# A change to a kernel

A Trainium2 kernel in Tile for eight cores. Each change is traced through the code before it is run; then its result is given, and at the end why.

## The inputs

From the reference program:

~~~python
D_MODEL = 1024
BATCH = 1
SEQ = 1024
DEPTH = 1
D_HEAD = 64
A_WIDTH = D_MODEL // 4
B_HEADS = (D_MODEL // 2) // D_HEAD
B_WIDTH = B_HEADS * D_HEAD
C_WIDTH = D_MODEL // 4
D_MIX = A_WIDTH + B_WIDTH + C_WIDTH
SPLIT_SIZES = (A_WIDTH, A_WIDTH, A_WIDTH,
               B_WIDTH, B_WIDTH, B_WIDTH,
               C_WIDTH, C_WIDTH)
IN_COLS = sum(SPLIT_SIZES)
DILATED_BRANCHES = ((128, 1), (512, 4), (2048, 16))
BLK = 128
NUM_BUCKETS = 32
MAX_DISTANCE = 2048
SHORT_CONV = 3
CONFORMER_CONV = 31
FFN_CONV = 3
D_FF = ((8 * D_MODEL // 3 + 127) // 128) * 128
EPS = 1e-6
NEG = -1e30
kernel_name = 'hybrid_shortconv_dilatedattn_conformer_trunk'
_drawn_inputs = setup_float32
def setup_float32(seed: int = 0) -> dict:
    key = jax.random.key(0)
    ks = jax.random.split(key, 20)
    f32 = jnp.float32
    def nrm(k, shape, scale):
        return jax.random.normal(k, shape, f32) * scale
    return {
        'x': nrm(ks[0], (BATCH, SEQ, D_MODEL), 1.0),
        'norm_mix_g': 1.0 + nrm(ks[1], (DEPTH, D_MODEL), 0.02),
        'w_in': nrm(ks[2], (DEPTH, D_MODEL, IN_COLS), D_MODEL ** -0.5),
        'conv_a_w': nrm(ks[3], (DEPTH, SHORT_CONV, A_WIDTH), SHORT_CONV ** -0.5),
        'conv_c_w': nrm(ks[4], (DEPTH, CONFORMER_CONV, C_WIDTH), CONFORMER_CONV ** -0.5),
        'conv_c_b': nrm(ks[5], (DEPTH, C_WIDTH), 0.02),
        'ln_c_g': 1.0 + nrm(ks[6], (DEPTH, C_WIDTH), 0.02),
        'ln_c_b': nrm(ks[7], (DEPTH, C_WIDTH), 0.02),
        'out_norm_g': 1.0 + nrm(ks[8], (DEPTH, D_MIX), 0.02),
        'w_out': nrm(ks[9], (DEPTH, D_MIX, D_MODEL), D_MIX ** -0.5),
        'norm_ffn_g': 1.0 + nrm(ks[10], (DEPTH, D_MODEL), 0.02),
        'w_up': nrm(ks[11], (DEPTH, D_MODEL, 2 * D_FF), D_MODEL ** -0.5),
        'conv_f_w': nrm(ks[12], (DEPTH, FFN_CONV, 2 * D_FF), FFN_CONV ** -0.5),
        'w_down': nrm(ks[13], (DEPTH, D_FF, D_MODEL), D_FF ** -0.5),
        'rel_bias': nrm(ks[14], (NUM_BUCKETS, B_HEADS), 0.5),
        'final_g': 1.0 + nrm(ks[15], (D_MODEL,), 0.02),
    }
def setup_float32(seed=0):
    import zlib
    import numpy as np
    out = dict(_drawn_inputs(seed))
    spreads = {}
    factors = {'conv_c_b': 3.675,
     'ln_c_g': 5.919,
     'ln_c_b': 7.292,
     'out_norm_g': 3.947,
     'norm_ffn_g': 5.157,
     'final_g': 2.867}
    for name, (base, spread) in spreads.items():
        noise = np.random.default_rng([zlib.crc32(name.encode()), seed]).standard_normal(out[name].shape)
        drawn = base * np.exp(spread * noise) if base else spread * noise
        out[name] = __import__('jax').numpy.asarray(drawn.astype(out[name].dtype))
    for name, factor in factors.items():
        out[name] = (out[name] * factor).astype(out[name].dtype)
    return out
def setup_inputs():
    return {k: jnp.asarray(v).astype(jnp.bfloat16) for k, v in setup_float32(0).items()}
~~~

## The kernel

This version passes the check below. Parts that the changes do not touch are left out, as marked.

~~~python
import math
import ml_dtypes
import numpy as np
import concourse.bass as bass
import concourse.tile as tile
from concourse import mybir
BF = mybir.dt.bfloat16
F32 = mybir.dt.float32
AF = mybir.ActivationFunctionType
ALU = mybir.AluOpType
AX = mybir.AxisListType
NEG = -1e30
EPS = 1e-6
S = 1024
D = 1024
DFF = 2816
L1, L3 = 383, 255
def input_shard_spec():
    return {}
def _bucket(dist):
    d = np.maximum(dist, 1).astype(np.float32)
    large = 16 + (np.log(d / np.float32(16)) / np.float32(math.log(128.0)) * np.float32(16)).astype(np.int32)
    large = np.minimum(large, 31)
    return np.where(dist < 16, dist, large)
# ... lines 25 to 46 left out
    ident = np.eye(128, dtype=np.float32)
# ... lines 48 to 59 left out
def kernel(tc, ins, outs):
# ... lines 61 to 63 left out
    w_in = ins["w_in"][0].rearrange("(k p) n -> p k n", p=128)
# ... lines 65 to 75 left out
    scr = nc.dram_tensor("c_scr", [1, ohw], BF)
# ... lines 77 to 79 left out
    with ExitStack() as st:
# ... lines 81 to 84 left out
        early = early_cm.enter_context(tc.sbuf_pool(name="early", bufs=1))
        def PS(shape, dt=F32, name="ps"):
            return psum.tile(shape, dt, name=name, tag="ps")
        MS = mybir.EngineType
        ms1 = ExitStack()
        ms1.enter_context(tc.manual_schedule(engines={MS.PE, MS.Activation, MS.DVE, MS.Pool, MS.SP}))
        rb = pool.tile([33, 1], BF, name="rb")
        nc.vector.memset(rb[32:33, :], 1.0)
        xts = []
        xT = early.tile([128, 8, 32 + S], BF, name="xT")
        vec = early.tile([70, 128], BF, name="vec")
        vecb = early.tile([24, 128], BF, name="vecb")
        cfl = pool.tile([44, 3, 128], BF, name="cf")
        gb8 = early.tile([8, 64], BF, name="gb8")
        VO = {}
        rows = [0, 0]
        def vrow(eng, which, nm, src, n):
            t = (vec, vecb)[which]
            r = rows[which]
            eng.dma_start(out=t[r : r + n, :], in_=src)
            VO[nm] = (which, r)
            rows[which] += n
        wqkv = early.tile([128, 8, 192], BF, name="wqkv")
        oht = early.tile([33, ohw], BF, name="oht")
        idn = pool.tile([128, 384], BF, name="idn")
        cst = early.tile([128, 1548], BF, name="cst")
        nc.scalar.dma_start(out=oht[:], in_=oh_t[:, :])
        nc.scalar.dma_start(out=idn[:], in_=cst_t[:, 0:384])
        ident = idn[:, 0:128]
# ... lines 114 to 121 left out
        def load_x(i):
            xt = early.tile([128, D], BF, name="xt", tag="xt", bufs=8)
            nc.sync.dma_start(out=xt[:], in_=x[128 * i : 128 * i + 128, :])
            xts.append(xt)
        load_x(0)
        nc.sync.dma_start(out=rb[0:32, :], in_=ins["rel_bias"][:, bass.ds(pid, 1)])
        for i in range(1, 4):
            load_x(i)
        for j in range(3):
            nc.sync.dma_start(
                out=wqkv[:, :, 64 * j : 64 * j + 64],
                in_=w_in[:, :, bass.ds(pid * 64 + 768 + 512 * j, 64)],
            )
        for i in range(4, 8):
            load_x(i)
        hmask = pool.tile([128, 1], F32, name="hmask")
        nc.sync.dma_start(out=hmask[:], in_=hm_t[bass.ds(pid, 1), :].rearrange("a p -> p a"))
        Rr = early.tile([128, 32 + S], F32, name="Rr")
        ones = pool.tile([128, 4, 128], BF, name="ones")
# ... lines 141 to 144 left out
        one1 = pool.tile([128, 1], F32, name="one1")
        nc.vector.memset(one1[:], 1.0)
        nc.gpsimd.memset(xT[:, :, 0:32], 0.0)
        nc.gpsimd.memset(Rr[:, 0:32], 0.0)
        oT = [psacc.tile([128, 512], F32, name=f"oT{i}") for i in range(2)]
        def warm(n):
            for _ in range(n):
                nc.tensor.matmul(oT[0][:], lhsT=ones[:, 3, :], rhs=ones[:].rearrange("p a b -> p (a b)"), start=True, stop=True, skip_group_check=True)
        cmat = pool.tile([128, 2, 128], BF, name="cmat")
        nc.gpsimd.memset(cmat[:, 1, :], -1.0 / 256)
        mhalf = pool.tile([128, 4], F32, name="mhalf")
        nc.gpsimd.memset(mhalf[:], -0.5)
        warm(4)
        offs = np.cumsum([0] + [a.shape[1] for a in oh])
        nb = ohw // 128
        bp = PS([128, nb], name="bp")
        for b in range(nb):
            nc.tensor.matmul(bp[:, b : b + 1], lhsT=oht[:, 128 * b : 128 * b + 128], rhs=rb[:], start=True, stop=True)
        bvt = early.tile([128, nb], BF, name="bvt")
        nc.vector.tensor_copy(bvt[:], bp[:])
        bq = PS([nb, 128], BF, name="bq")
        nc.tensor.transpose(bq[:], bvt[:], ident)
        bvec = early.tile([nb, 128], BF, name="bvec")
        nc.vector.tensor_copy(bvec[:], bq[:])
        nc.gpsimd.dma_start(out=scr[:, :].rearrange("o (b p) -> (o b) p", p=128), in_=bvec[:])
        T12 = early.tile([128, 4, 256], BF, name="T12")
        T33 = early.tile([128, 2, 128], BF, name="T33")
        T1, TT1, T2, TT2 = (T12[:, i, :] for i in range(4))
        T3, TT3 = (T33[:, i, :] for i in range(2))
        w_c = early.tile([128, 8, 512], BF, name="w_c")
        w_a = early.tile([128, 8, 768], BF, name="w_a")
        for kk in range(2):
            nc.sync.dma_start(out=w_c[:, 4 * kk : 4 * kk + 4, :], in_=w_in[:, 4 * kk : 4 * kk + 4, 2304:2816])
            if kk == 0:
                nc.sync.dma_start(out=T12[:], in_=bass.AP(scr, 0, [[1, 128], [L1, 4], [1, 256]]))
                nc.sync.dma_start(out=T33[:], in_=bass.AP(scr, int(offs[4]), [[1, 128], [L3, 2], [1, 128]]))
        nc.sync.dma_start(out=cst[:], in_=cst_t[:, 384:1932])
        vrow(nc.sync, 1, "ca", ins["conv_a_w"][0].rearrange("j (h p) -> (j h) p", p=128), 6)
        vrow(nc.sync, 1, "cb", ins["conv_c_b"][0].rearrange("(h p) -> h p", p=128), 2)
        for kk in range(2):
            nc.sync.dma_start(out=w_a[:, 4 * kk : 4 * kk + 4, :], in_=w_in[:, 4 * kk : 4 * kk + 4, 0:768])
        vrow(nc.sync, 1, "lg", ins["ln_c_g"][0].rearrange("(h p) -> h p", p=128), 2)
        vrow(nc.sync, 1, "lb", ins["ln_c_b"][0].rearrange("(h p) -> h p", p=128), 2)
        nc.sync.dma_start(out=gb8[:], in_=ins["out_norm_g"][0, 256:768].rearrange("(h p) -> h p", p=64))
        dg = early.tile([128, 62, 128], BF, name="dg")
        P1 = early.tile([128, 8, 256], BF, name="P1")
        P2a = early.tile([128, 4, 256], BF, name="P2a")
        P2b = early.tile([128, 4, 128], BF, name="P2b")
        P3 = early.tile([128, 8, 128], BF, name="P3")
        qa = early.tile([65, S], BF, name="qa")
        ka = early.tile([65, S], BF, name="ka")
        vT = early.tile([64, S], BF, name="vT")
        dr = early.tile([65, 1024], BF, name="dr")
        num = early.tile([64, 1024], BF, name="num")
        Vb = []
        for b in range(3):
            vb = early.tile([128, 8, 128], BF, name=f"V{b}")
            nc.gpsimd.memset(vb[:, :, 64:128], 1.0)
            Vb.append(vb)
        nc.gpsimd.memset(ka[64:65, :], 1.0)
        woa = early.tile([128, 2, D], BF, name="woa")
        wob = early.tile([64, 8, D], BF, name="wob")
        woc = early.tile([128, 2, D], BF, name="woc")
        nc.sync.dma_start(out=wob[:], in_=w_out[256:768, :].rearrange("(k p) n -> p k n", p=64))
        vrow(nc.sync, 1, "goa", ins["out_norm_g"][0, 0:256].rearrange("(h p) -> h p", p=128), 2)
        vrow(nc.sync, 1, "goc", ins["out_norm_g"][0, 768:1024].rearrange("(h p) -> h p", p=128), 2)
        vrow(nc.sync, 1, "gf", ins["norm_ffn_g"][0].rearrange("(h p) -> h p", p=128), 8)
        nc.sync.dma_start(out=woa[:], in_=w_out[0:256, :].rearrange("(k p) n -> p k n", p=128))
        nc.sync.dma_start(out=woc[:], in_=w_out[768:1024, :].rearrange("(k p) n -> p k n", p=128))
        nc.sync.dma_start(out=cfl[:], in_=ins["conv_f_w"][0].rearrange("j (m p) -> m j p", p=128))
        wup01 = pool.tile([128, 2, 8, 2, 256], BF, name="wup01", tag="gather")
        wup = []
        def load_wup(t, c):
            for hf in range(2):
                o = hf * DFF + 256 * c
                nc.sync.dma_start(out=t[:, :, hf, :], in_=w_up[:, :, o : o + 256])
            wup.append(t)
        for c in range(2):
            load_wup(wup01[:, c], c)
        vecT = [pool.tile([128, 70], F32, name="vecT"), pool.tile([128, 24], F32, name="vecTb")]
        def vtrans(which):
            n = rows[which]
            vps = PS([128, n], BF, name="vps")
            nc.tensor.transpose(vps[:], (vec, vecb)[which][0:n, :], ident[0:n, 0:n])
            nc.vector.tensor_copy(vecT[which][:, 0:n], vps[:])
        def V(nm, i=0):
            w, r = VO[nm]
            return vecT[w][:, r + i : r + i + 1]
        ss = pool.tile([128, 8], F32, name="ss")
        rs = pool.tile([128, 8], F32, name="rs")
        rsb = pool.tile([128, 2, 8], BF, name="rsb")
        junk = early.tile([128, D], BF, name="junk")
        def xtile(i):
            tp = PS([128, 8, 128], BF, name="tp")
            for k in range(8):
                nc.tensor.transpose(tp[:, k, :], xts[i][:, 128 * k : 128 * k + 128], ident)
            nc.scalar.activation(junk[:], xts[i][:], AF.Square, accum_out=ss[:, i : i + 1])
            nc.vector.tensor_copy(xT[:, :, 32 + 128 * i : 160 + 128 * i], tp[:])
        def rstd(n):
            g = slice(4 * n, 4 * n + 4)
            nc.gpsimd.tensor_scalar(rs[:, g], ss[:, g], 1.0 / D, EPS, op0=ALU.mult, op1=ALU.add)
            nc.gpsimd.tensor_tensor(rs[:, g], rs[:, g], mhalf[:], op=ALU.pow)
            nc.gpsimd.tensor_copy(rsb[:, 0, g], rs[:, g])
            nc.gpsimd.tensor_tensor(rsb[:, 1, g], rs[:, g], rsb[:, 0, g], op=ALU.subtract)
        def rows_of_rstd(n):
            rp = PS([128, 4, 128], name="rrp")
            for j in range(4):
                for w in range(2):
                    nc.tensor.matmul(
                        rp[:, j, :],
                        lhsT=rsb[:, w, 4 * n + j : 4 * n + j + 1].to_broadcast([128, 128]),
                        rhs=ident,
                        start=(w == 0),
                        stop=(w == 1),
                    )
            return lambda: nc.scalar.copy(Rr[:, 32 + 512 * n : 544 + 512 * n], rp[:].rearrange("p j q -> p (j q)"))
        zps, zvs = {}, {}
        def zqk(n):
            xs = slice(32 + 512 * n, 544 + 512 * n)
            zps[n] = PS([128, 512], name="zqk")
            for k in range(8):
                nc.tensor.matmul(zps[n][:], lhsT=wqkv[:, k, 0:128], rhs=xT[:, k, xs], start=(k == 0), stop=(k == 7))
        def zv(n):
            xs = slice(32 + 512 * n, 544 + 512 * n)
            zvs[n] = PS([64, 512], name="zv")
            for k in range(8):
                nc.tensor.matmul(zvs[n][:], lhsT=wqkv[:, k, 128:192], rhs=xT[:, k, xs], start=(k == 0), stop=(k == 7))
        def evac(n):
            sl = slice(512 * n, 512 * n + 512)
            xs = slice(32 + 512 * n, 544 + 512 * n)
            nc.vector.scalar_tensor_tensor(qa[0:64, sl], zps[n][0:64, :], 0.125, Rr[0:64, xs], op0=ALU.mult, op1=ALU.mult)
            nc.vector.tensor_tensor(ka[0:64, sl], zps[n][64:128, :], Rr[64:128, xs], op=ALU.mult)
        def evacv(n):
            sl = slice(512 * n, 512 * n + 512)
            xs = slice(32 + 512 * n, 544 + 512 * n)
            nc.vector.tensor_tensor(vT[:, sl], zvs[n][:], Rr[0:64, xs], op=ALU.mult)
        xtile(0)
        vtrans(0)
        nc.vector.tensor_scalar(cmat[:, 0, :], ident, -1.0 / 256, None, op0=ALU.add)
        for i in range(1, 4):
            xtile(i)
        for k in range(8):
            nc.vector.tensor_scalar(wqkv[:, k, :], wqkv[:, k, :], V("g_mix", k), None, op0=ALU.mult)
        dga = 0
        def dgs(n):
            nonlocal dga
            for i in range(dga, dga + n):
                h, j = i // 31, i % 31
                nc.gpsimd.tensor_scalar(dg[:, 2 * j + h, :], ident, V("cc", 2 * j + h), 0.5, op0=ALU.mult, op1=ALU.mult)
            dga += n
        dgs(9)
        rstd(0)
        dgs(8)
        warm(3)
        zqk(0)
        rrp0 = rows_of_rstd(0)
        for i in range(4, 8):
            xtile(i)
        rrp0()
        rstd(1)
        dgs(45)
        zv(0)
        rrp1 = rows_of_rstd(1)
        rrp1()
        evac(0)
        evacv(0)
        zqk(1)
        zv(1)
        pact = nc.scalar.partition_id() * 128
        pdve = nc.vector.partition_id() * 128
        hTo = early.tile([128, 8, 160], BF, name="hTo")
        xTo = pool.tile([128, 8, 130], BF, name="xTo")
        for k in range(8):
            nc.scalar.activation(hTo[:, k, :], xT[:, k, bass.ds(pact, 160)], AF.Copy, scale=V("g_mix", k))
        evac(1)
        def own():
            ro = pool.tile([128, 160], BF, name="ro")
            nc.vector.tensor_copy(ro[:], Rr[:, bass.ds(pdve, 160)])
            nc.vector.tensor_tensor(hTo[:], hTo[:], ro[:].unsqueeze(1).to_broadcast([128, 8, 160]), op=ALU.mult)
            nc.vector.tensor_copy(xTo[:], xT[:, :, bass.ds(pdve + 30, 130)])
        def vtrans3(b):
            vp = PS([128, 8, 64], BF, name="vp")
            for i in range(8):
                if b == 0:
                    src = vT[:, 128 * i : 128 * i + 128]
                elif b == 1:
                    r, n = i // 2, i % 2
                    src = vT[:, 512 * n + r : 512 * n + 512 : 4]
                else:
                    src = vT[:, i : 1024 : 8]
                nc.tensor.transpose(vp[:, i, :], src, ident[0:64, 0:64])
            nc.scalar.copy(Vb[b][:, :, 0:64], vp[:])
        u = pool.tile([128, 2, 160], BF, name="u")
        def cproj(h):
            cp = PS([128, 2, 160], name="cp")
            for j in (1, 0):
                for k in range(8):
                    c = 256 * j + 128 * h
                    nc.tensor.matmul(cp[:, j, :], lhsT=w_c[:, k, c : c + 128], rhs=hTo[:, k, :], start=(k == 0), stop=(k == 7))
            th = pool.tile([128, 160], F32, name=f"sig{h}")
            nc.scalar.activation(th[:], cp[:, 1, :], AF.Tanh, scale=0.5)
            return lambda: nc.vector.scalar_tensor_tensor(u[:, h, :], th[:], 1.0, cp[:, 0, :], op0=ALU.add, op1=ALU.mult)
        asb = pool.tile([128, 2, 3, 132], BF, name="asb")
        aps = {}
        def aproj(h, js):
            if js[0] == 0:
                aps[h] = PS([128, 3, 132], name="ap")
            ap = aps[h]
            for j in js:
                c = 256 * j + 128 * h
                for k in range(8):
                    nc.tensor.matmul(ap[:, j, :], lhsT=w_a[:, k, c : c + 128], rhs=hTo[:, k, 28:160], start=(k == 0), stop=(k == 7))
            if js[-1] == 2:
                nc.scalar.copy(asb[:, h, :, :], ap[:])
        q64, k64 = qa[0:64, :], ka[0:64, :]
        q4 = q64.rearrange("p (s r) -> p r s", r=4)
        k4 = k64.rearrange("p (s r) -> p r s", r=4)
        q8 = q64.rearrange("p (s r) -> p r s", r=8)
        k8 = k64.rearrange("p (s r) -> p r s", r=8)
        m1 = pool.tile([128, 8], BF, name="m1")
        m2 = pool.tile([128, 2, 4], BF, name="m2")
        m3 = pool.tile([128, 8], BF, name="m3")
        def score(dst, q, k, bias):
            nc.tensor.matmul(dst, lhsT=q, rhs=k, start=True, stop=False)
            nc.tensor.matmul(dst, lhsT=flip, rhs=bias, start=False, stop=True)
        def rmax(dst, src):
            nc.vector.tensor_reduce(dst, src, axis=AX.X, op=ALU.max)
        def qb(n):
            return q64[:, 128 * n : 128 * n + 128]
        def g1(n):
            sp = PS([128, 2, 256], name="sp")
            for j in range(2):
                score(sp[:, j, :], qb(n + j), k64[:, 128 * (n + j - 1) : 128 * (n + j + 1)], T1)
            rmax(m1[:, n : n + 2], sp[:])
        def g1e():
            sp = PS([128, 512], name="sp")
            score(sp[:, 0:256], qb(7), k64[:, 768:1024], T1)
            score(sp[:, 256:384], qb(0), k64[:, 0:128], T1[:, 128:256])
            rmax(m1[:, 7:8], sp[:, 0:256])
            rmax(m1[:, 0:1], sp[:, 256:384])
        def g2(rr):
            sp = PS([128, 2, 256], name="sp")
            for j in range(2):
                r = 2 * rr + j
                score(sp[:, j, :], q4[:, r, 128:256], k4[:, r, :], T2)
            rmax(m2[:, 1, 2 * rr : 2 * rr + 2], sp[:])
        def g2e():
            sp = PS([128, 4, 128], name="sp")
            for r in range(4):
                score(sp[:, r, :], q4[:, r, 0:128], k4[:, r, 0:128], T2[:, 128:256])
            rmax(m2[:, 0, :], sp[:])
        def g3(h):
            sp = PS([128, 4, 128], name="sp")
            for j in range(4):
                i = 4 * h + j
                score(sp[:, j, :], q8[:, i, :], k8[:, i, :], T3)
            rmax(m3[:, 4 * h : 4 * h + 4], sp[:])
        uc = pool.tile([128, 2, 130], BF, name="uc")
        cps = []
        def conv(h, lo, hi):
            if lo == 0:
                cps.append(PS([128, 130], name="cvp"))
            for j in range(lo, hi):
                nc.tensor.matmul(cps[h][:], lhsT=dg[:, 2 * j + h, :], rhs=u[:, h, j : j + 130], start=(j == 0), stop=(j == 30))
            if hi == 31:
                nc.vector.tensor_scalar(uc[:, h, :], cps[h][:], V("cb", h), None, op0=ALU.add)
        own()
        g2(0)
        g2(1)
        evacv(1)
        u0 = cproj(0)
        g2e()
        X2 = pool.tile([128, 4, 2, 4], BF, name="X2")
        nc.vector.tensor_tensor(
            X2[:],
            m2[:].rearrange("p n r -> p r n").unsqueeze(3).to_broadcast([128, 4, 2, 4]),
            mk2.unsqueeze(1).unsqueeze(1).to_broadcast([128, 4, 2, 4]),
            op=ALU.mult,
        )
        u1 = cproj(1)
        u0()
        g3(0)
        u1()
        g3(1)
        X3 = pool.tile([128, 8, 8], BF, name="X3")
        nc.vector.tensor_tensor(
            X3[:],
            m3[:].unsqueeze(2).to_broadcast([128, 8, 8]),
            mk3.unsqueeze(1).to_broadcast([128, 8, 8]),
            op=ALU.mult,
        )
        conv(0, 0, 8)
        g1(1)
        conv(0, 8, 16)
        g1(3)
        conv(0, 16, 24)
        g1(5)
        g1e()
# ... lines 443 to 449 left out
        mj = pool.tile([128, 8], BF, name="mj")
# ... lines 451 to 454 left out
        for n in range(2):
            for j in range(4):
# ... lines 457 to 462 left out
                )
        nc.vector.tensor_copy(qa[64:65, 0:512], rp[0][64:65, :])
        nc.scalar.copy(qa[64:65, 512:1024], rp[1][64:65, :])
        for b in range(3):
            vtrans3(b)
        conv(1, 6, 31)
        gbps = PS([64, 8], BF, name="gbps")
        nc.tensor.transpose(gbps[:], gb8[:], ident[0:8, 0:8])
        gbT = pool.tile([64, 8], F32, name="gbT")
        nc.vector.tensor_copy(gbT[:], gbps[:])
        for h in range(8):
            nc.vector.tensor_scalar(wob[:, h, :], wob[:, h, :], gbT[:, h : h + 1], None, op0=ALU.mult)
        ya = pool.tile([128, 2, 130], BF, name="ya")
        yaf = pool.tile([128, 2, 130], F32, name="yaf")
        def apath(h):
            ah = pool.tile([128, 132], F32, name=f"ah{h}")
            nc.vector.tensor_tensor(ah[:], asb[:, h, 2, :], asb[:, h, 0, :], op=ALU.mult)
            ta = pool.tile([128, 130], F32, name=f"ta{h}")
            nc.vector.tensor_scalar(ta[:], ah[:, 0:130], V("ca", h), None, op0=ALU.mult)
            for j in (1, 2):
                nc.vector.scalar_tensor_tensor(ta[:], ah[:, j : j + 130], V("ca", 2 * j + h), ta[:], op0=ALU.mult, op1=ALU.add)
            nc.vector.tensor_tensor(yaf[:, h, :], asb[:, h, 1, 2:132], ta[:], op=ALU.mult)
        qf4 = qa[:].rearrange("p (s r) -> p r s", r=4)
        kf4 = ka[:].rearrange("p (s r) -> p r s", r=4)
        qf8 = qa[:].rearrange("p (s r) -> p r s", r=8)
        kf8 = ka[:].rearrange("p (s r) -> p r s", r=8)
        onec = pool.tile([128, 3], BF, name="onec")
        nc.vector.memset(onec[:, 0:1], 1.0 / 256)
        nc.vector.memset(onec[:, 1:2], 1.0 / 512)
        nc.vector.memset(onec[:, 2:3], 1.0 / 1024)
        mid = pool.tile([2, 2], BF, name="mid")
        nc.vector.tensor_scalar(mid[:], ident[0:2, 0:2], hmask[0:2, :], None, op0=ALU.mult)
        def row_rstd(nm, sq, n, col, kp=128, halo=None):
            st_ = PS([128, 2], name=nm + "s")
            for c, t in ((0, 2), (1, 0)):
                for h in range(n):
                    nc.tensor.matmul(st_[:, c : c + 1], lhsT=sq[:, h, t : t + 128], rhs=onec[0:kp, col : col + 1], start=(h == 0), stop=(h == n - 1))
            yield
            sb_ = pool.tile([128, 2], F32, name=nm + "b")
            nc.vector.tensor_scalar(sb_[:], st_[:], EPS, None, op0=ALU.add)
            r_ = pool.tile([128, 2], BF, name=nm + "r")
            nc.gpsimd.tensor_tensor(r_[:], sb_[:], mhalf[:, 0:2], op=ALU.pow)
            yield
            rp_ = PS([128, 130], name=nm + "p")
            nc.tensor.matmul(rp_[:, 2:130], lhsT=r_[:, 0:1].to_broadcast([128, 128]), rhs=ident, start=True, stop=True)
            nc.tensor.matmul(rp_[:, 0:2], lhsT=r_[0:2, 1:2].to_broadcast([2, 128]), rhs=halo if halo is not None else ident[0:2, 0:2], start=True, stop=True)
            yield rp_
        def cpath():
# ... lines 511 to 514 left out
            dc = pool.tile([128, 2, 130], F32, name="dc")
            nc.vector.tensor_copy(dc[:], cen[:])
            sq2 = pool.tile([128, 2, 130], BF, name="sq2")
            nc.vector.tensor_tensor(sq2[:], dc[:], dc[:], op=ALU.mult)
            yield
            r = row_rstd("rc", sq2, 2, 0)
            next(r)
            next(r)
            yield
            rc = next(r)
            du = pool.tile([128, 2, 130], F32, name="du")
            for h in range(2):
                nc.vector.scalar_tensor_tensor(du[:, h, :], dc[:, h, :], V("lg", h), rc[:], op0=ALU.mult, op1=ALU.mult)
            for h in range(2):
                nc.vector.tensor_scalar(du[:, h, :], du[:, h, :], V("lb", h), None, op0=ALU.add)
            ec = pool.tile([128, 2, 130], F32, name="ec")
            nc.scalar.activation(ec[:], du[:], AF.Tanh, scale=0.5)
            nc.vector.tensor_scalar(ec[:], ec[:], 0.5, 0.5, op0=ALU.mult, op1=ALU.add)
            nc.vector.tensor_tensor(du[:], ec[:], du[:], op=ALU.mult)
            sqc = pool.tile([128, 2, 130], BF, name="sqc")
# ... lines 535 to 544 left out
        yc = pool.tile([128, 2, 130], BF, name="yc")
        cgen = cpath()
        first = [True, True]
        def pv(bank, dst, v, p, last=False):
            nc.tensor.matmul(dst, lhsT=v, rhs=p, start=first[bank], stop=last, skip_group_check=True)
            first[bank] = False
        o4 = [t[:].rearrange("p (s r) -> p r s", r=4) for t in oT]
        o8 = [t[:].rearrange("p (s r) -> p r s", r=8) for t in oT]
        def s1(kk):
            sp = PS([128, 2, 256], name="sp")
            for j in range(2):
                kb = 2 * kk + j
                w = 256 if kb < 7 else 128
                score(sp[:, j, 0:w], ka[:, 128 * kb : 128 * kb + 128], qa[:, 128 * kb : 128 * kb + w], TT1[:, 0:w])
            if kk < 3:
                nc.scalar.activation(P1[:, 2 * kk : 2 * kk + 2, :], sp[:], AF.Exp)
            else:
                nc.scalar.activation(P1[:, 6, :], sp[:, 0, :], AF.Exp)
                nc.scalar.activation(P1[:, 7, 0:128], sp[:, 1, 0:128], AF.Exp)
        def v1(kk):
            for kb in (2 * kk, 2 * kk + 1):
                for j in range(2 if kb < 7 else 1):
                    q = kb + j
                    pv(q // 4, oT[q // 4][:, 128 * (q % 4) : 128 * (q % 4) + 128], Vb[0][:, kb, :], P1[:, kb, 128 * j : 128 * j + 128])
        def s2(rr):
            sp = PS([128, 2, 256], name="sp")
            for j in range(2):
                r = 2 * rr + j
                score(sp[:, j, :], kf4[:, r, 0:128], qf4[:, r, :], TT2)
            nc.scalar.activation(P2a[:, 2 * rr : 2 * rr + 2, :], sp[:], AF.Exp)
        def v2(rr):
            for r in (2 * rr, 2 * rr + 1):
                pv(0, o4[0][:, r, :], Vb[1][:, 2 * r, :], P2a[:, r, 0:128])
                pv(1, o4[1][:, r, :], Vb[1][:, 2 * r, :], P2a[:, r, 128:256])
        def s2b():
            sp = PS([128, 4, 128], name="sp")
            for r in range(4):
                score(sp[:, r, :], kf4[:, r, 128:256], qf4[:, r, 128:256], TT2[:, 0:128])
            nc.scalar.activation(P2b[:], sp[:], AF.Exp)
        def v2b():
            for r in range(4):
                pv(1, o4[1][:, r, :], Vb[1][:, 2 * r + 1, :], P2b[:, r, :])
        def s3(h):
            sp = PS([128, 4, 128], name="sp")
            for j in range(4):
                i = 4 * h + j
                score(sp[:, j, :], kf8[:, i, :], qf8[:, i, :], TT3)
            nc.scalar.activation(P3[:, 4 * h : 4 * h + 4, :], sp[:], AF.Exp)
        def v3(h):
            for bk in range(2):
                for i in range(4 * h, 4 * h + 4):
                    pv(bk, o8[bk][:, i, :], Vb[2][:, i, :], P3[:, i, 64 * bk : 64 * bk + 64], last=(i == 7))
        ev = [(s1, v1, 0), (s1, v1, 1), (s1, v1, 2), (s1, v1, 3), (s2, v2, 0), (s2, v2, 1), (lambda _: s2b(), lambda _: v2b(), 0), (s3, v3, 0), (s3, v3, 1)]
        for i, (a, _, k) in enumerate(ev):
            a(k)
            if i >= 2:
                ev[i - 2][1](ev[i - 2][2])
            if i in (1, 4, 7):
                next(cgen)
        for _, b, k in ev[-2:]:
            b(k)
        gate = pool.tile([64, 2], BF, name="gate")
        ysend = pool.tile([64, 8, 130], BF, name="ysend")
        yrecv = pool.tile([64, 8, 130], BF, name="yrecv")
        nc.vector.memset(ysend[:, 0, 0:2], 0.0)
        rdb = pool.tile([128, 8], BF, name="rdb")
        dps = PS([128, 8], name="dps")
        nc.vector.tensor_copy(dr[64:65, 0:512], oT[0][64:65, :])
        nc.scalar.copy(dr[64:65, 512:1024], oT[1][64:65, :])
        nc.scalar.copy(num[:, 0:512], oT[0][0:64, :])
        nc.vector.tensor_copy(num[:, 512:1024], oT[1][0:64, :])
        next(cgen)
        aproj(0, [0])
        for bk in range(2):
            for j in range(4):
                n = 4 * bk + j
                nc.tensor.matmul(dps[:, n : n + 1], lhsT=dr[64:65, 128 * n : 128 * n + 128], rhs=ones[64:65, 3, 0:1], start=True, stop=True)
        with nc.allow_low_precision("the product is rounded to bf16"):
            nc.vector.reciprocal(rdb[:], dps[:])
        aproj(0, [1])
        for bk in range(2):
            rps = PS([64, 4, 128], name="rps")
            for j in range(4):
                n = 4 * bk + j
                nc.tensor.matmul(rps[:, j, :], lhsT=rdb[:, n : n + 1].to_broadcast([128, 64]), rhs=ident, start=True, stop=True)
            nc.vector.tensor_tensor(
                ysend[:, 4 * bk : 4 * bk + 4, 2:130],
                rps[:],
                num[:, 512 * bk : 512 * bk + 512].rearrange("p (s t) -> p s t", s=4),
                op=ALU.mult,
            )
        nc.vector.tensor_copy(ysend[:, 1:8, 0:2], ysend[:, 0:7, 128:130])
        groups = [list(range(8))]
        with tc.collective(replica_groups=groups, shared_outs=[yrecv[:]], sems=1) as cc:
            (recv,) = cc.sems
            inc = cc.remote_dma_broadcast_einops(yrecv[:], ysend[:], remote_sem=recv, rearrange="R p S f -> S p R f")
            cc.wait_inc(recv, inc, acquire=[yrecv[:]])
        ones256, ones512, ones1024 = ones[:, 0, :], ones[:, 1, :], ones[:, 2, :]
        def colsum(dst, lhsT, rhs3, n):
            for h in range(n):
                nc.tensor.matmul(dst, lhsT=lhsT, rhs=rhs3[:, h, :], start=(h == 0), stop=(h == n - 1))
        aproj(0, [2])
        apath(0)
        aproj(1, [0, 1, 2])
        apath(1)
        next(cgen)
        sq3 = pool.tile([128, 2, 130], BF, name="sq3")
        nc.vector.tensor_tensor(sq3[:], yaf[:], yaf[:], op=ALU.mult)
        cfps = PS([128, 3, 64], BF, name="cfps")
        for j in range(3):
            nc.tensor.transpose(cfps[:, j, 0:44], cfl[:, j, :], ident[0:44, 0:44])
        cfT = pool.tile([128, 3, 44], F32, name="cfT")
        nc.scalar.copy(cfT[:], cfps[:, :, 0:44])
        ra = row_rstd("ra", sq3, 2, 0)
        next(ra)
        next(ra)
        sqb = pool.tile([64, 8, 130], BF, name="sqb", tag="sq")
        nc.vector.tensor_tensor(sqb[:], yrecv[:], yrecv[:], op=ALU.mult)
        rap = next(ra)
        for h in range(2):
            nc.vector.scalar_tensor_tensor(ya[:, h, :], yaf[:, h, :], V("goa", h), rap[:], op0=ALU.mult, op1=ALU.mult)
        rbg = row_rstd("rb", sqb, 8, 1, kp=64)
        next(rbg)
        next(rbg)
        def mslices(m0):
            nm = min(3, 8 - m0)
            return nm, slice(m0, m0 + nm), [slice(128 * m, 128 * m + 128) for m in range(m0, m0 + nm)]
        x2b = pool.tile([128, 8, 130], F32, name="x2p")
        x2T = pool.tile([128, 8, 130], BF, name="x2T")
        sqf = pool.tile([128, 8, 130], BF, name="sqf", tag="sq")
        xg = pool.tile([128, 8, 130], BF, name="xg")
        rbn = pool.tile([128, 130], F32, name="rbn")
        for m0 in (0, 3, 6):
            nm, mt, mc = mslices(m0)
            op = PS([128, nm, 130], name="op")
            for j in range(nm):
                for h in range(8):
                    nc.tensor.matmul(op[:, j, :], lhsT=wob[:, h, mc[j]], rhs=yrecv[:, h, :], start=(h == 0), stop=(h == 7))
            if m0 == 0:
                rb_ = next(rbg)
                nc.scalar.copy(rbn[:], rb_[:])
            nc.vector.tensor_tensor(x2b[:, mt, :], op[:], rbn[:].unsqueeze(1).to_broadcast([128, nm, 130]), op=ALU.mult)
            nc.vector.tensor_tensor(x2b[:, mt, :], x2b[:, mt, :], xTo[:, mt, :], op=ALU.add)
        for m0 in (0, 3, 6):
            nm, mt, mc = mslices(m0)
            op = PS([128, nm, 130], name="op")
            for j in range(nm):
                for h in range(2):
                    nc.tensor.matmul(op[:, j, :], lhsT=woc[:, h, mc[j]], rhs=yc[:, h, :], start=(h == 0), stop=False)
                for h in range(2):
                    nc.tensor.matmul(op[:, j, :], lhsT=woa[:, h, mc[j]], rhs=ya[:, h, :], start=False, stop=(h == 1))
            nc.vector.tensor_tensor(x2T[:, mt, :], op[:], x2b[:, mt, :], op=ALU.add)
            nc.vector.tensor_tensor(sqf[:, mt, :], x2T[:, mt, :], x2T[:, mt, :], op=ALU.mult)
            for j in range(nm):
                nc.scalar.mul(xg[:, m0 + j, :], x2T[:, m0 + j, :], V("gf", m0 + j))
        early_cm.close()
        late = st.enter_context(tc.sbuf_pool(name="late", bufs=1, reuse_waits="tile"))
        for c in range(2, 11):
            t = late.tile([128, 8, 2, 256], BF, name=f"wup{c}")
            if c == 4:
                nc.sync.dma_start(out=gate[:], in_=ysend[:, 1, 0:2])
            load_wup(t, c)
        wdn = []
        for c in range(11):
            t = late.tile([128, 2, D], BF, name=f"wdn{c}")
            nc.sync.dma_start(out=t[:], in_=w_down[:, 2 * c : 2 * c + 2, :])
            wdn.append(t)
        gfin = late.tile([128, D], BF, name="gfin")
        nc.sync.dma_start(out=gfin[:], in_=ins["final_g"][:].unsqueeze(0).to_broadcast([128, D]))
        rfg = row_rstd("rf", sqf, 8, 2, halo=mid[:])
        next(rfg)
        next(rfg)
        rf = next(rfg)
        h2T = pool.tile([128, 8, 130], BF, name="h2T")
        for h in range(2):
# ... lines 720 to 722 left out
        gT = late.tile([128, 22, 128], BF, name="gT")
        dn = [psacc.tile([128, 512], F32, name=f"oT{i}") for i in range(2)]
# ... lines 725 to 735 left out
        def down(m):
            for h in range(2):
                nc.tensor.matmul(
                    dn[h][:],
                    lhsT=gT[:, m, :],
                    rhs=wdn[m // 2][:, m % 2, 512 * h : 512 * h + 512],
                    start=False,
                    stop=(m == 21),
                    skip_group_check=True,
                )
        for m in range(22):
            up = PS([128, 2, 130], name="up")
            cv = []
            for j in range(2):
# ... lines 750 to 752 left out
                t = wk.tile([128, 128], F32, name=f"t{j}", tag=f"t{j}")
# ... lines 754 to 759 left out
            sg = wk.tile([128, 128], F32, name="sg", tag="sg")
# ... lines 761 to 766 left out
        fs = pool.tile([128, 4], F32, name="fs")
        jk = late.tile([128, 512], BF, name="jk")
# ... lines 769 to 773 left out
        ob = late.tile([128, D], BF, name="ob")
# ... lines 775 to 778 left out
        oall = pool.tile([128, 8, D], BF, name="oall", tag="gather")
# ... lines 780 to 785 left out
~~~

## The check

Each version is built for the chip and then run in the instruction-level simulator with its race detector on. The run must end, and the outputs must be finite and agree with the reference within bounds. A version can fail by a data race, a semaphore race, a deadlock, NaN or inf, wrong values, a read of memory that it has not written, or a refusal by the build. The simulator fills memory that was never written with NaN and refuses most reads of bytes that still belong to an earlier tile. Tile gives a tile its slot at its first write; tiles of one tag take their slots in the order in which the code first writes them, while other ready work may be reordered; a deadlock over slots is found when the kernel is built.

## Change 1, to the kernel above

~~~diff
--- before.py
+++ after.py
@@ -150,6 +150,33 @@
         def warm(n):
             for _ in range(n):
                 nc.tensor.matmul(oT[0][:], lhsT=ones[:, 3, :], rhs=ones[:].rearrange("p a b -> p (a b)"), start=True, stop=True, skip_group_check=True)
+        w_c = early.tile([128, 8, 512], BF, name="w_c")
+        w_a = early.tile([128, 8, 768], BF, name="w_a")
+        dg = early.tile([128, 62, 128], BF, name="dg")
+        P1 = early.tile([128, 8, 256], BF, name="P1")
+        P2a = early.tile([128, 4, 256], BF, name="P2a")
+        P2b = early.tile([128, 4, 128], BF, name="P2b")
+        P3 = early.tile([128, 8, 128], BF, name="P3")
+        qa = early.tile([65, S], BF, name="qa")
+        ka = early.tile([65, S], BF, name="ka")
+        vT = early.tile([64, S], BF, name="vT")
+        dr = early.tile([65, 1024], BF, name="dr")
+        num = early.tile([64, 1024], BF, name="num")
+        Vb = []
+        for b in range(3):
+            vb = early.tile([128, 8, 128], BF, name=f"V{b}")
+            nc.vector.memset(vb[:, :, 64:128], 1.0)
+            Vb.append(vb)
+        nc.vector.memset(ka[64:65, :], 1.0)
+        nc.vector.memset(qa[64:65, :], 0.0)
+        onec = pool.tile([128, 3], BF, name="onec")
+        nc.vector.memset(onec[:, 0:1], 1.0 / 256)
+        nc.vector.memset(onec[:, 1:2], 1.0 / 512)
+        nc.vector.memset(onec[:, 2:3], 1.0 / 1024)
+        gate = pool.tile([64, 2], BF, name="gate")
+        ysend = pool.tile([64, 8, 130], BF, name="ysend")
+        yrecv = pool.tile([64, 8, 130], BF, name="yrecv")
+        nc.vector.memset(ysend[:, 0, 0:2], 0.0)
         cmat = pool.tile([128, 2, 128], BF, name="cmat")
         nc.gpsimd.memset(cmat[:, 1, :], -1.0 / 256)
         mhalf = pool.tile([128, 4], F32, name="mhalf")
@@ -171,8 +198,6 @@
         T33 = early.tile([128, 2, 128], BF, name="T33")
         T1, TT1, T2, TT2 = (T12[:, i, :] for i in range(4))
         T3, TT3 = (T33[:, i, :] for i in range(2))
-        w_c = early.tile([128, 8, 512], BF, name="w_c")
-        w_a = early.tile([128, 8, 768], BF, name="w_a")
         for kk in range(2):
             nc.sync.dma_start(out=w_c[:, 4 * kk : 4 * kk + 4, :], in_=w_in[:, 4 * kk : 4 * kk + 4, 2304:2816])
             if kk == 0:
@@ -181,27 +206,9 @@
         nc.sync.dma_start(out=cst[:], in_=cst_t[:, 384:1932])
         vrow(nc.sync, 1, "ca", ins["conv_a_w"][0].rearrange("j (h p) -> (j h) p", p=128), 6)
         vrow(nc.sync, 1, "cb", ins["conv_c_b"][0].rearrange("(h p) -> h p", p=128), 2)
-        for kk in range(2):
-            nc.sync.dma_start(out=w_a[:, 4 * kk : 4 * kk + 4, :], in_=w_in[:, 4 * kk : 4 * kk + 4, 0:768])
         vrow(nc.sync, 1, "lg", ins["ln_c_g"][0].rearrange("(h p) -> h p", p=128), 2)
         vrow(nc.sync, 1, "lb", ins["ln_c_b"][0].rearrange("(h p) -> h p", p=128), 2)
         nc.sync.dma_start(out=gb8[:], in_=ins["out_norm_g"][0, 256:768].rearrange("(h p) -> h p", p=64))
-        dg = early.tile([128, 62, 128], BF, name="dg")
-        P1 = early.tile([128, 8, 256], BF, name="P1")
-        P2a = early.tile([128, 4, 256], BF, name="P2a")
-        P2b = early.tile([128, 4, 128], BF, name="P2b")
-        P3 = early.tile([128, 8, 128], BF, name="P3")
-        qa = early.tile([65, S], BF, name="qa")
-        ka = early.tile([65, S], BF, name="ka")
-        vT = early.tile([64, S], BF, name="vT")
-        dr = early.tile([65, 1024], BF, name="dr")
-        num = early.tile([64, 1024], BF, name="num")
-        Vb = []
-        for b in range(3):
-            vb = early.tile([128, 8, 128], BF, name=f"V{b}")
-            nc.gpsimd.memset(vb[:, :, 64:128], 1.0)
-            Vb.append(vb)
-        nc.gpsimd.memset(ka[64:65, :], 1.0)
         woa = early.tile([128, 2, D], BF, name="woa")
         wob = early.tile([64, 8, D], BF, name="wob")
         woc = early.tile([128, 2, D], BF, name="woc")
@@ -211,6 +218,8 @@
         vrow(nc.sync, 1, "gf", ins["norm_ffn_g"][0].rearrange("(h p) -> h p", p=128), 8)
         nc.sync.dma_start(out=woa[:], in_=w_out[0:256, :].rearrange("(k p) n -> p k n", p=128))
         nc.sync.dma_start(out=woc[:], in_=w_out[768:1024, :].rearrange("(k p) n -> p k n", p=128))
+        for kk in range(2):
+            nc.sync.dma_start(out=w_a[:, 4 * kk : 4 * kk + 4, :], in_=w_in[:, 4 * kk : 4 * kk + 4, 0:768])
         nc.sync.dma_start(out=cfl[:], in_=ins["conv_f_w"][0].rearrange("j (m p) -> m j p", p=128))
         wup01 = pool.tile([128, 2, 8, 2, 256], BF, name="wup01", tag="gather")
         wup = []
@@ -292,24 +301,22 @@
                 h, j = i // 31, i % 31
                 nc.gpsimd.tensor_scalar(dg[:, 2 * j + h, :], ident, V("cc", 2 * j + h), 0.5, op0=ALU.mult, op1=ALU.mult)
             dga += n
-        dgs(9)
+        dgs(5)
         rstd(0)
-        dgs(8)
-        warm(3)
+        dgs(10)
+        rstd(1)
+        dgs(47)
+        warm(2)
         zqk(0)
         rrp0 = rows_of_rstd(0)
         for i in range(4, 8):
             xtile(i)
         rrp0()
-        rstd(1)
-        dgs(45)
-        zv(0)
         rrp1 = rows_of_rstd(1)
         rrp1()
         evac(0)
-        evacv(0)
         zqk(1)
-        zv(1)
+        zv(0)
         pact = nc.scalar.partition_id() * 128
         pdve = nc.vector.partition_id() * 128
         hTo = early.tile([128, 8, 160], BF, name="hTo")
@@ -356,7 +363,7 @@
                     nc.tensor.matmul(ap[:, j, :], lhsT=w_a[:, k, c : c + 128], rhs=hTo[:, k, 28:160], start=(k == 0), stop=(k == 7))
             if js[-1] == 2:
                 nc.scalar.copy(asb[:, h, :, :], ap[:])
-        q64, k64 = qa[0:64, :], ka[0:64, :]
+        q64, k64 = qa[:], ka[:]
         q4 = q64.rearrange("p (s r) -> p r s", r=4)
         k4 = k64.rearrange("p (s r) -> p r s", r=4)
         q8 = q64.rearrange("p (s r) -> p r s", r=8)
@@ -410,9 +417,11 @@
                 nc.vector.tensor_scalar(uc[:, h, :], cps[h][:], V("cb", h), None, op0=ALU.add)
         own()
         g2(0)
+        evacv(0)
         g2(1)
+        zv(1)
+        u0 = cproj(0)
         evacv(1)
-        u0 = cproj(0)
         g2e()
         X2 = pool.tile([128, 4, 2, 4], BF, name="X2")
         nc.vector.tensor_tensor(
@@ -421,8 +430,16 @@
             mk2.unsqueeze(1).unsqueeze(1).to_broadcast([128, 4, 2, 4]),
             op=ALU.mult,
         )
+        gbps = PS([64, 8], BF, name="gbps")
+        nc.tensor.transpose(gbps[:], gb8[:], ident[0:8, 0:8])
+        gbT = pool.tile([64, 8], F32, name="gbT")
+        nc.vector.tensor_copy(gbT[:], gbps[:])
+        def wobg(h):
+            nc.scalar.mul(wob[:, h, :], wob[:, h, :], gbT[:, h : h + 1])
         u1 = cproj(1)
         u0()
+        wobg(0)
+        wobg(1)
         g3(0)
         u1()
         g3(1)
@@ -433,6 +450,8 @@
             mk3.unsqueeze(1).to_broadcast([128, 8, 8]),
             op=ALU.mult,
         )
+        for h in range(2, 6):
+            wobg(h)
         conv(0, 0, 8)
         g1(1)
         conv(0, 8, 16)
@@ -466,12 +485,6 @@
         for b in range(3):
             vtrans3(b)
         conv(1, 6, 31)
-        gbps = PS([64, 8], BF, name="gbps")
-        nc.tensor.transpose(gbps[:], gb8[:], ident[0:8, 0:8])
-        gbT = pool.tile([64, 8], F32, name="gbT")
-        nc.vector.tensor_copy(gbT[:], gbps[:])
-        for h in range(8):
-            nc.vector.tensor_scalar(wob[:, h, :], wob[:, h, :], gbT[:, h : h + 1], None, op0=ALU.mult)
         ya = pool.tile([128, 2, 130], BF, name="ya")
         yaf = pool.tile([128, 2, 130], F32, name="yaf")
         def apath(h):
@@ -486,10 +499,6 @@
         kf4 = ka[:].rearrange("p (s r) -> p r s", r=4)
         qf8 = qa[:].rearrange("p (s r) -> p r s", r=8)
         kf8 = ka[:].rearrange("p (s r) -> p r s", r=8)
-        onec = pool.tile([128, 3], BF, name="onec")
-        nc.vector.memset(onec[:, 0:1], 1.0 / 256)
-        nc.vector.memset(onec[:, 1:2], 1.0 / 512)
-        nc.vector.memset(onec[:, 2:3], 1.0 / 1024)
         mid = pool.tile([2, 2], BF, name="mid")
         nc.vector.tensor_scalar(mid[:], ident[0:2, 0:2], hmask[0:2, :], None, op0=ALU.mult)
         def row_rstd(nm, sq, n, col, kp=128, halo=None):
@@ -603,16 +612,14 @@
                 next(cgen)
         for _, b, k in ev[-2:]:
             b(k)
-        gate = pool.tile([64, 2], BF, name="gate")
-        ysend = pool.tile([64, 8, 130], BF, name="ysend")
-        yrecv = pool.tile([64, 8, 130], BF, name="yrecv")
-        nc.vector.memset(ysend[:, 0, 0:2], 0.0)
         rdb = pool.tile([128, 8], BF, name="rdb")
         dps = PS([128, 8], name="dps")
         nc.vector.tensor_copy(dr[64:65, 0:512], oT[0][64:65, :])
         nc.scalar.copy(dr[64:65, 512:1024], oT[1][64:65, :])
         nc.scalar.copy(num[:, 0:512], oT[0][0:64, :])
         nc.vector.tensor_copy(num[:, 512:1024], oT[1][0:64, :])
+        wobg(6)
+        wobg(7)
         next(cgen)
         aproj(0, [0])
         for bk in range(2):
@@ -643,37 +650,29 @@
         def colsum(dst, lhsT, rhs3, n):
             for h in range(n):
                 nc.tensor.matmul(dst, lhsT=lhsT, rhs=rhs3[:, h, :], start=(h == 0), stop=(h == n - 1))
-        aproj(0, [2])
-        apath(0)
-        aproj(1, [0, 1, 2])
-        apath(1)
-        next(cgen)
-        sq3 = pool.tile([128, 2, 130], BF, name="sq3")
-        nc.vector.tensor_tensor(sq3[:], yaf[:], yaf[:], op=ALU.mult)
-        cfps = PS([128, 3, 64], BF, name="cfps")
-        for j in range(3):
-            nc.tensor.transpose(cfps[:, j, 0:44], cfl[:, j, :], ident[0:44, 0:44])
-        cfT = pool.tile([128, 3, 44], F32, name="cfT")
-        nc.scalar.copy(cfT[:], cfps[:, :, 0:44])
-        ra = row_rstd("ra", sq3, 2, 0)
-        next(ra)
-        next(ra)
-        sqb = pool.tile([64, 8, 130], BF, name="sqb", tag="sq")
-        nc.vector.tensor_tensor(sqb[:], yrecv[:], yrecv[:], op=ALU.mult)
-        rap = next(ra)
-        for h in range(2):
-            nc.vector.scalar_tensor_tensor(ya[:, h, :], yaf[:, h, :], V("goa", h), rap[:], op0=ALU.mult, op1=ALU.mult)
-        rbg = row_rstd("rb", sqb, 8, 1, kp=64)
-        next(rbg)
-        next(rbg)
         def mslices(m0):
             nm = min(3, 8 - m0)
             return nm, slice(m0, m0 + nm), [slice(128 * m, 128 * m + 128) for m in range(m0, m0 + nm)]
         x2b = pool.tile([128, 8, 130], F32, name="x2p")
         x2T = pool.tile([128, 8, 130], BF, name="x2T")
-        sqf = pool.tile([128, 8, 130], BF, name="sqf", tag="sq")
+        sqf = pool.tile([128, 8, 130], BF, name="sqf")
         xg = pool.tile([128, 8, 130], BF, name="xg")
         rbn = pool.tile([128, 130], F32, name="rbn")
+        sqb = pool.tile([64, 8, 130], BF, name="sqb")
+        sq3 = pool.tile([128, 2, 130], BF, name="sq3")
+        cfT = pool.tile([128, 3, 44], F32, name="cfT")
+        aproj(0, [2])
+        apath(0)
+        aproj(1, [0, 1, 2])
+        cfps = PS([128, 3, 64], BF, name="cfps")
+        for j in range(3):
+            nc.tensor.transpose(cfps[:, j, 0:44], cfl[:, j, :], ident[0:44, 0:44])
+        nc.scalar.copy(cfT[:], cfps[:, :, 0:44])
+        next(cgen)
+        apath(1)
+        warm(5)
+        nc.vector.tensor_tensor(sqb[:], yrecv[:], yrecv[:], op=ALU.mult)
+        nc.vector.tensor_tensor(sq3[:], yaf[:], yaf[:], op=ALU.mult)
         for m0 in (0, 3, 6):
             nm, mt, mc = mslices(m0)
             op = PS([128, nm, 130], name="op")
@@ -681,8 +680,17 @@
                 for h in range(8):
                     nc.tensor.matmul(op[:, j, :], lhsT=wob[:, h, mc[j]], rhs=yrecv[:, h, :], start=(h == 0), stop=(h == 7))
             if m0 == 0:
+                rbg = row_rstd("rb", sqb, 8, 1, kp=64)
+                next(rbg)
+                next(rbg)
+                ra = row_rstd("ra", sq3, 2, 0)
+                next(ra)
+                next(ra)
                 rb_ = next(rbg)
                 nc.scalar.copy(rbn[:], rb_[:])
+                rap = next(ra)
+                for h in range(2):
+                    nc.vector.scalar_tensor_tensor(ya[:, h, :], yaf[:, h, :], V("goa", h), rap[:], op0=ALU.mult, op1=ALU.mult)
             nc.vector.tensor_tensor(x2b[:, mt, :], op[:], rbn[:].unsqueeze(1).to_broadcast([128, nm, 130]), op=ALU.mult)
             nc.vector.tensor_tensor(x2b[:, mt, :], x2b[:, mt, :], xTo[:, mt, :], op=ALU.add)
         for m0 in (0, 3, 6):
~~~

### Trace

1. The hunks, in order.
 - a) After `warm`: `w_c`, `w_a`, `dg`, `P1`..`num`, `Vb`, `onec`, `gate`, `ysend` and `yrecv` are declared earlier. Their memsets move from `gpsimd` to `vector`. A new memset of `qa[64:65, :]` is added.
 - b) The old declarations are removed. The `w_a` loads move behind the `woc` load on the sync queue.
 - c) The dg/rstd block: `dgs(9), rstd(0), dgs(8), warm(3)` becomes `dgs(5), rstd(0), dgs(10), rstd(1), dgs(47), warm(2)`. The later `rstd(1)`, `dgs(45)`, early `zv(0)` and `evacv(0)` go, and `zv(0)` replaces `zv(1)` there.
 - d) `q64, k64` become the full 65 rows.
 - e) `evacv(0)`, `zv(1)` and `evacv(1)` are placed around `g2` and `cproj(0)`.
 - f) The `gbps`/`gbT` transpose moves up. The wob scaling becomes `wobg` on ScalarE, spread over several places.
 - g) The tail: `sqb` and `sqf` lose `tag="sq"`. `cfps`, `next(cgen)`, `apath(1)` and `sq3` are reordered, `warm(5)` is added, and the `rb`/`ra` statistics move inside the `m0 == 0` branch.

2. Hunk a. Does every moved name still exist at its first use? `w_c` is loaded after its declaration, `Vb[b][:, :, 0:64]` is written by `vtrans3`, and `onec` is used in `row_rstd`. `VO` and `vrow` are untouched. The memset of `qa[64:65, :]` starts at partition 64 and `evac` writes rows 0 to 63, so the bytes are disjoint. The VectorE memsets target SBUF, which that engine can write. `yrecv` is still first written by the broadcast. This hunk closes.

3. Hunk b. The moved `w_a` load still precedes `aproj(0, [0])` in the code, and Tile derives that wait from the tile's access history. `cfl` and the wup loads simply follow it on the queue.

4. Hunk c, counts. 5 + 10 + 47 = 62, and dg has 62 slots; the old sum 9 + 8 + 45 is also 62. `dgs` reads `V("cc", ..)` from `vecT`, and `vtrans(0)` is above it. The dg side closes.

5. Hunk c, who writes `ss` before each `rstd`? `rstd(n)` begins with `nc.gpsimd.tensor_scalar(rs[:, g], ss[:, g], 1.0 / D, EPS, ...)` where `g = slice(4 * n, 4 * n + 4)`. The only printed writer of `ss` is in `xtile(i)`: `nc.scalar.activation(junk[:], xts[i][:], AF.Square, accum_out=ss[:, i : i + 1])`.
 - The calls above the block are `xtile(0)` and `for i in range(1, 4): xtile(i)`, so columns 0, 1, 2 and 3 are written.
 - `rstd(0)`: g = 0:4, all four columns written. Good.
 - `rstd(1)`: g = 4:8. In the changed text it stands after `dgs(10)` and before `dgs(47)`, `warm(2)`, `zqk(0)` and `rows_of_rstd(0)`.
 - Only after those comes `for i in range(4, 8): xtile(i)`, the writer of columns 4 to 7.

6. Could something reorder this in the kernel's favour? Tile builds its dependencies from the traced order. At the trace of `rstd(1)` no earlier access to `ss[:, 4:8]` exists, so there is no read-after-write edge to `xtile(4..7)`. The later accumulator writes become write-after-read against the Pool read, so they wait for it. Pool and Activation are also listed in `manual_schedule`. The Pool instruction therefore reads columns 4 to 7 before any of them has been written.

7. Could those bytes hold something valid? `ss` is one `pool.tile([128, 8], F32, name="ss")`, allocated once under its own tag, with no memset printed. Its first write is `ss[:, 0:1]`, and columns 4 to 7 stay unwritten. The simulator keeps NaN there. If the read were let through, `rs[:, 4:8]` would become NaN, then `rsb[:, :, 4:8]`, and `rows_of_rstd(1)` would broadcast it into `Rr[:, 544:1056]`. `evac(1)` would multiply it into `qa` and `ka`, reaching every core. No later `rstd(1)` repairs it, because that call was deleted. The fault is the read itself.

8. Hunk d. K becomes 65: the added product is `qa` row 64 (0.0) times `ka` row 64 (1.0), which is 0. The write of the row maxima into `qa[64:65, ..]` comes after the printed `g1`, `g2` and `g3` reads, so Tile holds it behind them. Values are unchanged; this closes.

9. Hunk e, PSUM slots, walked in code order. Live after `zqk(1)` and `zv(0)`: two tiles. `evac(1)` frees zqk, leaving zv0. g2(0) makes two live, and its rmax frees one. `evacv(0)` frees zv0. Then g2(1) comes and goes, zv1, cp0 (two live), and `evacv(1)` frees zv1. g2e and gbps each come and go beside cp0; cp1 joins before `u0()`. At most two or three are live and every reader is emitted before the next need. The bufs of `psum` are in left-out lines, but no growth over the old order shows. Is `zvs[0]` written before `evacv(0)`? Yes, by `zv(0)` above.

10. Hunk f. `nc.scalar.mul(wob[:, h, :], wob[:, h, :], gbT[:, h : h + 1])` has the form already used for `xg`, with a per-partition operand. h covers 0,1, then 2..5, then 6,7, all before the `op` matmuls read `wob`. `gb8` is loaded above. This closes.

11. Hunk g. `warm(5)` overwrites `oT[0]` after `dr` and `num` copied it out, and Tile orders that bank's accesses. The generators keep three `next` calls each: `rbg` and `ra` run 1, 2, 3 with `op` live beside them, about three banks. `ya` is written before the second `m0` loop reads it. `cgen` still receives five calls; its left-out lines are not guessed at. Separate `sqb` and `sqf` tags add 8 x 130 x 2 = 2080 bytes per partition. Early sums to about 142 KB and pool to about 56 KB against the 208 KiB that the Trainium skill gives as usable on its SBUF page, leaving more than 5 KiB.

12. Weighing. Every hunk but one closes. `rstd(1)` ahead of `xtile(4..7)` reads `ss[:, 4:8]` unwritten on every schedule, early in the run, before any collective or output. The forecast is a read of never-written memory; the NaN it carries would be the second sign.

Verdict before the run: it reads memory that it has not written, or goes out of bounds (chance of passing: 3 in 100).

### Result

The version read memory that it had not written, or went out of bounds.

~~~text
concourse.bass_interp.WorkerFailure: Worker process crashed during simulation: 1 (exit code 1), 2 (exit code 1), 3 (exit code 1), 4 (exit code 1), 5 (exit code 1), 6 (exit code 1), 7 (exit code 1), 8 (exit code 1)
Worker 1 raised RuntimeError: Attempt to read data for sbuf tensor ss_250 (id: 59) accessed memory that's uninitialized
(The other workers' errors are in this exception's `raised`, and on stderr.)
~~~

## Trying a fix

Steps 5 to 7 found it. The message's `ss_250` (id 59) is the tile `ss`, and the read is `rstd(1)` taking `ss[:, 4:8]` before `xtile(4)` to `xtile(7)`. The call belongs after that loop, with `dgs(47)` behind it, so that Pool keeps the changed order.

~~~diff
--- before.py
+++ after.py
@@ -305,6 +305,4 @@
         rstd(0)
         dgs(10)
-        rstd(1)
-        dgs(47)
         warm(2)
         zqk(0)
@@ -313,4 +311,6 @@
             xtile(i)
         rrp0()
+        rstd(1)
+        dgs(47)
         rrp1 = rows_of_rstd(1)
         rrp1()
~~~

All eight columns of `ss` are written before their readers, and `rsb` before `rows_of_rstd(1)`. Pool still issues 5, 10 and 47 diagonals around the two `rstd` calls, 62 in all, before `conv` needs them. No tile or PSUM slot is added. What remains is a fault in the tail that the early stop hid: `warm(5)` on `oT[0]`, or the left-out lines of `cpath`. Both look ordered, so a pass is likely. Chance of passing: 87 in 100.

The patched version passed the check.

The pass confirms that the call's place was the fault, and the patch cures it: each read of `ss` now follows its writer. The patched version was not run on a chip. It gives up the change's place for `rstd(1)` and `dgs(47)` ahead of `xtile(4)`, so those 47 diagonals now queue on Pool behind `rstd(1)`, which waits for the squares of the last four tiles. The other hunks passed together; no run tested one alone. The printed code shows no second place to mend.

## Why change 1 failed

The deciding rule comes from the check's description and from how dependencies are traced: a read waits only for writes traced before it, and most reads of bytes never written are refused, this Pool `tensor_scalar`'s among them. Before the change, `for i in range(4, 8): xtile(i)` stood above `rstd(1)`, so the accumulator writes ordered the read.

A chip would be harmed too (not run): by the code, `rs[:, 4:8]` would come from whatever bytes lay there.

The trace in hindsight. The forecast was right. Steps 5 to 7 decided it: the columns written before the call, the missing dependency, and the unwritten bytes.

Step 1 is false in part in "Their memsets move from `gpsimd` to `vector`": only those of `Vb` and of `ka[64:65, :]` change engine, while those of `onec` and `ysend` were on `nc.vector` already. Nothing in the forecast rests on it.

Steps 9 and 11 rest partly on left-out lines: the size of `psum`, and the bufs of `pool` in the space sum. The patched version keeps everything outside the `rstd(1)`/`dgs(47)` placement, so its pass settles both doubts as far as the check goes: the PSUM order and the space.

To carry over. When a change moves a reader of a tile that is filled in parts, list which of the parts it reads have a writer traced above the new place; a read traced before its writer does not wait for it.
